# A change to a kernel

A Trainium2 kernel in raw Bass. Each change is traced through the code before it is run; then its result is given, and at the end why.

## The inputs

From the reference program:

~~~python
D_MODEL = 1024
BATCH = 1
SEQ = 256
DEPTH = 2
N_MIXERS = 2
N_RET_LAYERS = (DEPTH + 1) // 2
N_CONV_LAYERS = DEPTH // 2
RET_HEADS = D_MODEL // 256
RET_QK_DIM = D_MODEL // RET_HEADS
RET_V_DIM = 2 * D_MODEL // RET_HEADS
RET_CHUNK = 128
ROPE_BASE = 10000.0
CONV_WIDTH = 31
FF_DIM = 7 * D_MODEL // 2
N_EXPERTS = 8
TOP_K = 2
EPS = 1e-6
kernel_name = "hybrid_retention_conformer_moe"
_drawn_inputs = setup_inputs
def setup_inputs(seed: int = 0) -> dict:
    key = jax.random.key(seed)
    ks = jax.random.split(key, 20)
    f32 = jnp.float32
    D, F, E = D_MODEL, FF_DIM, N_EXPERTS
    ret_in = 2 * RET_HEADS * RET_QK_DIM + 2 * RET_HEADS * RET_V_DIM
    ret_v = RET_HEADS * RET_V_DIM
    def nrm(k, shape, fan_in):
        return jax.random.normal(k, shape, f32) * (fan_in ** -0.5)
    def gain(k, shape):
        return 1.0 + 0.02 * jax.random.normal(k, shape, f32)
    def bias(k, shape):
        return 0.02 * jax.random.normal(k, shape, f32)
    return {
        "x": jax.random.normal(ks[0], (BATCH, SEQ, D), f32),
        "positions": jnp.broadcast_to(jnp.arange(SEQ, dtype=jnp.int32)[None, :], (BATCH, SEQ)),
        "norm_mix_g": gain(ks[1], (DEPTH, D)),
        "norm_ffn_g": gain(ks[2], (DEPTH, D)),
        "final_norm_g": gain(ks[3], (D,)),
        "ret_w_in": nrm(ks[4], (N_RET_LAYERS, D, ret_in), D),
        "ret_w_out": nrm(ks[5], (N_RET_LAYERS, ret_v, D), ret_v),
        "conv_w_pw1": nrm(ks[6], (N_CONV_LAYERS, D, 2 * D), D),
        "conv_b_pw1": bias(ks[7], (N_CONV_LAYERS, 2 * D)),
        "conv_w_dw": nrm(ks[8], (N_CONV_LAYERS, CONV_WIDTH, D), CONV_WIDTH),
        "conv_b_dw": bias(ks[9], (N_CONV_LAYERS, D)),
        "conv_ln_g": gain(ks[10], (N_CONV_LAYERS, D)),
        "conv_ln_b": bias(ks[11], (N_CONV_LAYERS, D)),
        "conv_w_pw2": nrm(ks[12], (N_CONV_LAYERS, D, D), D),
        "conv_b_pw2": bias(ks[13], (N_CONV_LAYERS, D)),
        "ffn_w_gu": nrm(ks[14], (N_RET_LAYERS, D, 2 * F), D),
        "ffn_w_down": nrm(ks[15], (N_RET_LAYERS, F, D), F),
        "moe_w_router": nrm(ks[16], (N_CONV_LAYERS, D, E), D),
        "moe_w_gu": nrm(ks[17], (N_CONV_LAYERS, E, D, 2 * F), D),
        "moe_w_down": nrm(ks[18], (N_CONV_LAYERS, E, F, D), F),
    }
def setup_inputs(seed=0):
    import zlib
    import numpy as np
    out = dict(_drawn_inputs(seed))
    spreads = {}
    factors = {'final_norm_g': 9.07,
     'conv_b_pw1': 3.942,
     'conv_ln_g': 2.844,
     'conv_ln_b': 6.661,
     'conv_b_pw2': 4.827}
    for name, (base, spread) in spreads.items():
        noise = np.random.default_rng([zlib.crc32(name.encode()), seed]).standard_normal(out[name].shape)
        drawn = base * np.exp(spread * noise) if base else spread * noise
        out[name] = __import__('jax').numpy.asarray(drawn.astype(out[name].dtype))
    for name, factor in factors.items():
        out[name] = (out[name] * factor).astype(out[name].dtype)
    return out
~~~

## The kernel

This version passes the check below. Parts that the changes do not touch are left out, as marked.

~~~python
import numpy as np
import concourse.bass as bass
from concourse import mybir
from contextlib import ExitStack
SEQ, D, P = 256, 1024, 128
TILES = SEQ // P
HEADS, DQK, DV = 4, 256, 512
FF, NE = 3584, 8
TAPS = 31
EPS = 1e-6
BANK = 512
DC = D // P
RAW, SPLIT = 6, 3
BLK = 2048
STEPS = FF // BANK
STEP_BLOCKS = 6
B_OUT = 2 * (6 * D // BANK)
B_FFN = B_OUT + 2 * D // 256
B_PW1 = B_FFN + STEPS * STEP_BLOCKS
# ... lines 20 to 30 stand in the diff
S_MAIN = STEPS + SOLO * STEPS
MIXED = 8
ROUND = STEPS + 2
def trunk(nc, x, positions, norm_mix_g, norm_ffn_g, final_norm_g, ret_w_in, ret_w_out, conv_w_pw1,
          conv_b_pw1, conv_w_dw, conv_b_dw, conv_ln_g, conv_ln_b, conv_w_pw2, conv_b_pw2, ffn_w_gu,
          ffn_w_down, moe_w_router, moe_w_gu, moe_w_down, c_mats, c_freq, c_decay, c_route, out):
# ... lines 37 to 39 left out
    with ctx:
        ctx.enter_context(nc.allow_non_contiguous_dma(reason="small vectors"))
        cursor = [(nc.sbuf_base + 63) // 64 * 64]
        def at(name, shape, dt, where=None):
            size = int(np.prod(shape[1:])) * 4
            off = cursor[0] if where is None else where
            if where is None:
                cursor[0] += (size + 63) // 64 * 64
            assert off + size <= nc.sbuf_usable_end, (name, off + size)
            return nc.alloc_sbuf_tensor_at(name, shape, dt, offset=off)
# ... lines 50 to 53 left out
        z_at = cursor[0]
        z = at("z", [P, TILES, D], f32)
        xt_at = cursor[0]
        xx = at("xx", [P, DC, TILES, 2 * P], f32r)
        xh, xl, xmix = xx[:, :, :, 0:P], xx[:, :, :, P:2 * P], xx[:, :, :, HALF:HALF + P]
        gains_at = cursor[0]
        gains = at("gains", [P, 2, D], f32)
        mats = at("mats", [P, 6, P], f32)
        ident, earlier, ones, iota, fold, share = (mats[:, i, :] for i in range(6))
        small = at("small", [48, P], f32)
        smallT = at("smallT", [P, 48], f32)
# ... lines 65 to 70 stand in the diff
        mhalf = at("mhalf", [P, 8], f32)
        stage_at = cursor[0]
        o_at = stage_at
        one_row = at("one_row", [1, P], f32, o_at)
        qk = at("qk", [P, 2, TILES, D], f32, o_at)
        o = at("o", [P, HEADS, TILES, DV], f32, o_at)
        qT = at("qT", [P, 2 * HEADS, SEQ], f32, xt_at)
        kT = at("kT", [P, 2 * HEADS, SEQ], f32, xt_at + 8192)
        oTl = at("oTl", [P, 16, SEQ], f32r, xt_at)
        v_at = o_at + 16384
        v = at("v", [P, HEADS, TILES, DV], f32, v_at)
        oTh = at("oTh", [P, 16, SEQ], f32r, v_at)
# ... lines 83 to 87 left out
        S = at("S", [P, 2, 384], f32, r_at + 8192)
# ... lines 89 to 95 left out
        hT = at("hT", [P, 4, TILES, 2 * P], f32r, stage_at)
        hTh, hTl, hTmix = hT[:, :, :, 0:P], hT[:, :, :, P:2 * P], hT[:, :, :, HALF:HALF + P]
        sgate = at("sgate", [P, TILES, BANK], f32, stage_at + 8192)
        hid = at("hid", [P, TILES, BANK], f32, stage_at + 12288)
        gate_in, up_in = sgate[:, 0, :], hid[:, 0, :]
        gateT = sgate[:, 1, 0:2 * P].rearrange("p (c n) -> p c n", c=4)
        hidT = hid[:, 1, 0:2 * P].rearrange("p (c n) -> p c n", c=4)
# ... lines 103 to 114 stand in the diff
        hT32 = at("hT32", [P, DC, SEQ], f32, conv_at + 16384)
        m_at = conv_at + 24576
        yh = at("yh", [P, 2, D], f32r, m_at)
        yl = at("yl", [P, 2, D], f32r, m_at + 8192)
        spare = [at("spare0", [P, BLK], f32, m_at), at("spare1", [P, BLK], f32, conv_at + 8192),
                 at("spare2", [P, BLK], f32, m_at + 8192), at("spare3", [P, BLK], f32, conv_at + 16384)]
        ring = raw + spare
        onehot = at("onehot", [P, TILES, 2 * P], f32r, m_at + 16384)
        onehotT = at("onehotT", [P, 2, SEQ], f32r, m_at + 18432)
        identr = at("identr", [P, P], f32r, m_at + 20480)
        wr = at("wr", [P, DC, NE], f32, m_at + 20992)
# ... lines 126 to 130 left out
        lgT = at("lgT", [NE, SEQ], f32, m_at + 21632)
# ... lines 132 to 139 left out
        z_rows = nc.dram_tensor("z_rows", (SEQ + 1, D), f32, kind="Internal").ap()
        table = nc.dram_tensor("slot_table", (2 * NE * P, 1), f32, kind="Internal").ap()
        by_slot = table.rearrange("(p n) o -> p (n o)", p=P)
        xg = at("xg", [P, 4, D], f32, conv_at)
# ... lines 144 to 148 left out
        both = at("both", [P, TILES], f32, m_at + 21760)
# ... lines 150 to 165 left out
        bank = [ctx.enter_context(nc.psum_tensor(f"bank{i}", [P, BANK], f32)) for i in range(8)]
        def sem(name):
            return ctx.enter_context(nc.semaphore(name))
# ... lines 169 to 172 left out
        pe_done = sem("pe_done")
        whi_read = sem("whi_read")
        L = {n: sem(f"ld_{n}") for n in ("x0", "x1", "pos", "gain0", "gain1", "gain2", "gain3", "gain4", "mats", "ident",
# ... lines 176 to 182 left out
        z_done = sem("z_done")
# ... lines 184 to 205 left out
        hid_done = sem("hid_done")
        hT_ps = sem("hT_ps")
        hTh_done = sem("hTh_done")
        hTl_done = sem("hTl_done")
        small_ps = sem("small_ps")
# ... lines 211 to 217 stand in the diff
        pad_set = sem("pad_set")
        y_done = sem("y_done")
        mu_ps = sem("mu_ps")
        yc_done = sem("yc_done")
        sq_done = sem("sq_done")
# ... lines 223 to 290 left out
        scat_ps = sem("scat_ps")
        dve_seq = sem("dve_seq")
        act_seq = sem("act_seq")
        out_done = sem("out_done")
        QKT = [6, 7, 0, 1, 2, 3, 4, 5]
# ... lines 296 to 306 stand in the diff
        SCAT_LAST = [bank[0], bank[2], bank[4], bank[5]]
        SIDE_BANKS = [bank[1], bank[3]]
        SIDE_DOWN = [[bank[6], bank[7]], [bank[1], bank[3]]]
        SCAT_SIDE = [bank[6], bank[7], bank[1], bank[3]]
        SIDE_ROWS = [b[:, :].rearrange("p (c t n) -> p c t n", c=2, t=2) for b in SCAT_SIDE]
# ... lines 312 to 319 left out
        def landings(block, six=0):
            place = home(block, six)
            split_in_two = sum(home(b) == place for b in range(B_PW1, min(B_PW2, block + 1)))
            if isinstance(six, int) and block < B_MOE + MOE_BLOCKS:
                return sum(home(b) == place for b in range(block + 1)) + split_in_two
            count = block // RAW + 1 + split_in_two
            if block >= B_MOE:
                first = range(B_MOE, B_MOE + MOE_BLOCKS)
                count += sum(home(b) == place for b in first) - sum(b % RAW == place for b in first)
# ... lines 329 to 331 left out
        def steps_of(part):
            each = (STEPS - 1) // PARTS
            return range(part * each, (part + 1) * each)
# ... lines 335 to 351 left out
        def _(sp):
            for t in range(TILES):
                sp.dma_start(res[:, t, :], x[0, t * P:(t + 1) * P, :]).then_inc(L[f"x{t}"], 16)
# ... lines 355 to 372 left out
            for n in range(12):
                for half in range(2):
                    load(2 * n + half, cols(ret_w_in[0], half, n * BANK))
                if n == 0:
                    sp.dma_start(posi[:, :], positions[0].rearrange("(t p) -> p t", p=P)).then_inc(L["pos"], 16)
                    sp.dma_start(freq[:, :], c_freq.partition_broadcast(P)).then_inc(L["freq"], 16)
                    for i, w in enumerate((conv_b_dw, conv_ln_g, conv_ln_b)):
                        sp.dma_start(small[i * DC:(i + 1) * DC, :], w[0].rearrange("(c p) -> c p", p=P)).then_inc(L["small"], 16)
                    sp.dma_start(small[3 * DC:5 * DC, :], conv_b_pw1[0].rearrange("(c p) -> c p", p=P)).then_inc(L["small"], 16)
                    sp.dma_start(small[5 * DC:6 * DC, :], norm_ffn_g[1].rearrange("(c p) -> c p", p=P)).then_inc(L["small"], 16)
                    sp.dma_start(wdw[:, :, :], conv_w_dw[0].rearrange("k (c p) -> (k c) p", p=P)
                                 .rearrange("(a r) p -> r a p", a=2)).then_inc(L["wdw"], 16)
# ... lines 385 to 463 left out
            for t in range(TILES):
                for h in range(2):
                    sp.wait_ge(z_done, 16 + 2 * t + h + 1)
                    cols = slice(h * BANK, (h + 1) * BANK)
# ... lines 468 to 470 left out
        def _(pool):
# ... lines 472 to 479 left out
            root(0)
            for h in range(HEADS):
                pool.wait_ge(gr_var, h + 1)
                nc.gpsimd.tensor_tensor(gr[:, 1, 2 * h:2 * h + 2], gr[:, 0, 2 * h:2 * h + 2], mhalf[:, 0:2],
                                        ALU.pow).then_inc(gr_rstd, 1)
# ... lines 485 to 490 stand in the diff
            nc.gpsimd.memset(rk[:, 5, 0, :], 0.0).then_inc(moe_set, 1)
            nc.gpsimd.memset(fill[:, :], float(SEQ)).then_inc(fill_set, 1)
            nc.gpsimd.memset(tot[:, 0:1], 0.0).then_inc(yh_done, 2)
            nc.gpsimd.memset(tot[:, 1:2], 0.0).then_inc(yl_done, 2)
            nc.gpsimd.memset(tot[:, 2:3], 0.0).then_inc(scat_ps, 2)
# ... lines 496 to 499 left out
            def build_onehot(dst, place):
                for h in range(2):
                    for n in range(2 * TILES):
                        at_ = n % 2 * P + h * HALF
                        last = nc.gpsimd.tensor_scalar(dst[:, n // 2, at_:at_ + HALF], iota[:, h * HALF:(h + 1) * HALF],
# ... lines 505 to 507 left out
            def own(ins):
                seq[0] += 1
                ins.then_inc(pool_seq, 1)
                pool.wait_ge(pool_seq, seq[0])
            pool.wait_ge(fill_set, 1)
            nc.gpsimd.dma_start(by_slot, fill[:, :]).then_inc(table_set, 16)
            nc.gpsimd.dma_start(z_rows[SEQ:SEQ + 1, :].rearrange("o (a n) -> (o a) n", a=2),
# ... lines 515 to 553 left out
            for h in range(2):
                nc.gpsimd.dma_start(flat[1][h * HALF:(h + 1) * HALF, :], by_slot[0:HALF, :]).then_inc(table_read, 16)
# ... lines 556 to 584 left out
        def _(act):
            seq = [0]
            def own(ins):
                seq[0] += 1
                ins.then_inc(act_seq, 1)
                act.wait_ge(act_seq, seq[0])
            act.dma_start(mats[:, 0, :], c_mats[:, 0, :]).then_inc(L["ident"], 16)
            act.dma_start(gains[0:1, 0, :], norm_mix_g[0:1, :]).then_inc(L["gain0"], 16)
            act.dma_start(mats[:, 1:6, :], c_mats[:, 1:6, :]).then_inc(L["mats"], 16)
            def squares(k, tiles=range(TILES)):
                for t in tiles:
                    if k == 0:
                        act.wait_ge(L[f"x{t}"], 16)
# ... lines 598 to 602 left out
            def hi(base, six=0):
                base, six = absolute(base, six)
                place = home(base, six)
                act.wait_ge(landed_in[place], 16 * landings(base, six) + 16 * six)
                if base >= SPLIT:
                    act.wait_ge(whi_read, base - SPLIT + 1 + 6 * six)
                    act.wait_ge(lo_done, base - SPLIT + 1 + 6 * six)
                nc.scalar.activation(whi[base % SPLIT][:, :], ring[place][:, :], ACT.Copy).then_inc(hi_done, 1)
            def xh_evac(k, tiles=range(TILES)):
                for t in tiles:
                    for q in range(2):
                        act.wait_ge(zT_done, 4 * k + 2 * t + q + 1)
                        nc.scalar.activation(xh[:, 4 * q:4 * q + 4, t, :],
                                             bank[2 * t + q][:, :].rearrange("p (c n) -> p c n", c=4),
                                             ACT.Copy).then_inc(xh_done, 1)
# ... lines 618 to 621 left out
            act.dma_start(gains[:, 1, :], norm_ffn_g[0].partition_broadcast(P)).then_inc(L["gain1"], 16)
            act.dma_start(decay[:, :, :], c_decay).then_inc(L["decay"], 16)
            hi(1)
            def vg(n):
                act.wait_ge(pe_done, 2 * n + 2)
# ... lines 627 to 632 left out
            for n in range(1, 12):
                hi(2 * n)
                hi(2 * n + 1)
                if n == 1:
                    act.wait_ge(small_ps, 1)
                    nc.scalar.activation(smallT[:, :], bank[4][:, 256:304], ACT.Copy).then_inc(small_sb, 1)
                    nc.scalar.activation(wdwT[:, :], bank[4][:, 0:248], ACT.Copy).then_inc(small_sb, 1)
# ... lines 640 to 647 left out
            for h in range(HEADS):
                act.wait_ge(qkT_done, 2 * h + 1)
                nc.scalar.activation(qT[:, 2 * h:2 * h + 2, :], bank[QKT[2 * h]][:, :].rearrange("p (c n) -> p c n", c=2),
                                     ACT.Copy).then_inc(qTc, 1)
            def gate(h):
                for t in range(TILES):
                    act.wait_ge(o_free, 2 * h + t + 1)
                    act.wait_ge(gr_rstd, h + 1)
                    nc.scalar.activation(o[:, h, t, :], o[:, h, t, :], ACT.Copy,
                                         scale=gr[:, 1, 2 * h + t:2 * h + t + 1]).then_inc(gated, 1)
            def oTh_evac(h):
                for t in range(TILES):
                    act.wait_ge(oT_ps, 2 * h + t + 1)
                    nc.scalar.activation(oTh[:, 4 * h:4 * h + 4, t * P:(t + 1) * P],
                                         bank[6 + t][:, :].rearrange("p (c n) -> p c n", c=4), ACT.Copy).then_inc(oTh_done, 1)
# ... lines 663 to 677 left out
            act.wait_ge(z_done, 4)
            act.dma_start(gains[:, 0, :], norm_mix_g[1].partition_broadcast(P)).then_inc(L["gain2"], 16)
# ... lines 680 to 683 left out
            act.dma_start(gains[:, 1, :], norm_ffn_g[1].partition_broadcast(P)).then_inc(L["gain3"], 16)
            def silu(s, before, tiles, scaled=False):
                act.wait_ge(pe_done, before)
# ... lines 687 to 695 left out
            def hTh_evac(s, tiles):
                act.wait_ge(hT_ps, 2 * s)
                for t in range(tiles):
                    last = nc.scalar.activation(hTh[:, :, t, :],
                                                bank[2 + t][:, :].rearrange("p (c n) -> p c n", c=4), ACT.Copy)
# ... lines 701 to 710 left out
            hi(B_FFN + 2)
            hi(B_FFN + 3)
            hi(B_FFN + 4)
            silu(None, B_FFN + 2, TILES, True)
            hi(B_FFN + 5)
            hTh_evac(1, TILES)
            hi(B_FFN + 6)
            hi(B_FFN + 7)
            hi(B_FFN + 8)
            silu(1, B_FFN + 6, TILES, True)
            hi(B_FFN + 9)
            with act.Fori(0, STEPS - 2) as i:
                step(B_FFN + 10, i + 2, i)
# ... lines 724 to 775 stand in the diff
                nc.scalar.activation(sq[:, c, :], y[:, c, :], ACT.Square).then_inc(sq_done, 1)
            for t in range(TILES):
                act.wait_ge(lnr_done, 1)
                nc.scalar.activation(diag[:, t, :], ident, ACT.Copy, scale=lnv[:, 1, t:t + 1]).then_inc(lnd_done, 1)
            for c in range(DC):
                act.wait_ge(yn_done, c + 1)
                own(nc.scalar.activation(y[:, c, :], y[:, c, :], ACT.Silu, bias=smallT[:, 2 * DC + c:2 * DC + c + 1],
                                         scale=smallT[:, DC + c:DC + c + 1]))
                nc.scalar.activation(xh[:, c, :, :], y[:, c, :].rearrange("p (t n) -> p t n", t=TILES), ACT.Copy).then_inc(vh_done, 1)
            hi(B_PW2 + 3)
            hi(B_MOE)
            hi(B_MOE + 1)
            for t in range(TILES):
# ... lines 789 to 791 left out
                nc.scalar.activation(hT32[:, 0:4, t * P:(t + 1) * P],
                                     bank[2 * t][:, :].rearrange("p (c n) -> p c n", c=4), ACT.Copy).then_inc(hT32_done, 1)
            squares(3, (1,))
            for t in range(TILES):
                act.wait_ge(lgT_ps, t + 1)
                nc.scalar.activation(lgT[:, t * P:(t + 1) * P], bank[4 + t][0:NE, 0:P], ACT.Copy).then_inc(lgT_done, 1)
            for t in range(TILES):
                act.wait_ge(z_done, 12 + 2 * t + 2)
                act.wait_ge(rstd_done, 6 + t + 1)
                nc.scalar.activation(z[:, t, :], z[:, t, :], ACT.Copy, scale=rstd[:, t:t + 1]).then_inc(zn_done, 1)
            hi(B_MOE + 2)
            nc.scalar.activation(identr[:, :], ident, ACT.Copy).then_inc(identr_done, 1)
            act.wait_ge(lg_max, 1)
            nc.scalar.activation(rk[:, 0, :, :], rk[:, 7, :, :], ACT.Exp).then_inc(ex_done, 1)
            nc.scalar.activation(warm[:, 0:1], smallT[:, 0:1], ACT.Silu)
# ... lines 807 to 809 left out
            def xh_gathered(e, banks=bank):
                for q in range(2):
                    act.wait_ge(gather_ps, 2 * e + q + 1)
                    nc.scalar.activation(xh[:, 4 * q:4 * q + 4, 0, :], banks[q][:, :].rearrange("p (c n) -> p c n", c=4),
                                         ACT.Copy).then_inc(xeh_done, 1)
# ... lines 815 to 820 left out
            def ohT_evac(e, tiles):
                act.wait_ge(ohT_ps, e + 1)
                nc.scalar.activation(onehotT[:, 0:tiles, :],
                                     bank[6][:, 0:tiles * SEQ].rearrange("p (s n) -> p s n", s=tiles),
                                     ACT.Copy).then_inc(ohT_done, 1)
            def y_hi(used):
                act.wait_ge(pe_done, used)
                for n in range(2):
                    nc.scalar.activation(yh[:, 0, n * BANK:(n + 1) * BANK], DOWN[0][n][:, :], ACT.Copy).then_inc(yh_done, 1)
            def y_hi2(used):
                act.wait_ge(pe_done, used)
# ... lines 832 to 860 left out
            def gate_out(s, before):
                act.wait_ge(pe_done, before)
                act.wait_ge(hid_done, 2 * s)
                act.wait_ge(hT_ps, 2 * s)
                nc.scalar.activation(gate_in, bank[0][:, :], ACT.Copy).then_inc(silu_done, 1)
            def up_out(before):
                act.wait_ge(pe_done, before)
                nc.scalar.activation(up_in, bank[2][:, :], ACT.Copy).then_inc(hid_done, 1)
# ... lines 869 to 872 left out
            def hidT_hi(s):
                act.wait_ge(hid_done, 2 * s)
                nc.scalar.activation(hT[:, :, 0, HALF:P], hidT, ACT.Copy).then_inc(hTh_done, 1)
# ... lines 876 to 901 left out
            def side_gates_out(before):
                act.wait_ge(pe_done, before)
                nc.scalar.activation(side_hid[:, 1, :], SIDE_BANKS[1][:, :], ACT.Copy).then_inc(gate1_out, 1)
# ... lines 905 to 914 left out
            def hidden_hi(s, kind):
                if kind == FEW:
                    act.wait_ge(hid_done, hids(s))
                    nc.scalar.activation(hT[:, :, 0, HALF:P], hidT, ACT.Copy).then_inc(hTh_done, 1)
                else:
                    hTh_evac(s, 1)
            def gates(s, before, kind):
                act.wait_ge(pe_done, before)
                act.wait_ge(hid_done, hids(s))
                if kind == FEW:
                    act.wait_ge(hT_ps, 2 * s)
                    nc.scalar.activation(gate_in, bank[0][:, :], ACT.Copy).then_inc(silu_done, 1)
                else:
                    nc.scalar.activation(sgate[:, 0, :], bank[0][:, :], ACT.Silu).then_inc(silu_done, 3)
            def ups(s, before, kind):
                if kind == FEW:
                    up_out(before)
                    act.wait_ge(hT_ps, 2 * s + 1)
                    nc.scalar.activation(gate_sum, halves_of(bank[0])[0], ACT.Copy).then_inc(silu_done, 1)
# ... lines 934 to 939 left out
            def turned(s, kind):
                if kind == FEW:
# ... lines 942 to 944 left out
                    nc.scalar.activation(up_sum, halves_of(bank[2])[0], ACT.Copy).then_inc(hid_done, 1)
# ... lines 946 to 986 left out
            def side_y_hi():
                act.wait_ge(side_done, 1)
                act.wait_ge(tile1_free, 2 * MAINS)
                for n in range(2):
                    nc.scalar.activation(yh[:, 0, n * BANK:(n + 1) * BANK], SIDE_DOWN[0][n][:, :], ACT.Copy).then_inc(yh_done, 1)
                nc.scalar.activation(yh[:, 1, :], acc[:, :], ACT.Copy).then_inc(side_yh_done, 1)
# ... lines 993 to 1001 left out
            def main_onehotT_out(i):
                act.wait_ge(ohT_ps, i + SOLO + 1)
                nc.scalar.activation(onehotT[:, 0, :], bank[3][:, 0:SEQ], ACT.Copy).then_inc(ohT_done, 1)
# ... lines 1005 to 1072 left out
            nc.scalar.activation(onehotT[:, 0, :], bank[5][:, 0:SEQ], ACT.Copy).then_inc(ohT_done, 1)
            act.wait_ge(side_ohT_ps, 1)
            nc.scalar.activation(side_onehotT[:, :, :], bank[4][:, :].rearrange("p (s n) -> p s n", s=2),
                                 ACT.Copy).then_inc(side_ohT_done, 1)
            act.wait_ge(side_gather_ps, 1)
            for q in range(4):
                for t, xb in enumerate((xb0, xb1)):
                    nc.scalar.activation(xb[:, 2 * q:2 * q + 2, 0:P], SIDE_ROWS[q][:, :, t, :],
                                         ACT.Copy).then_inc(side_xh_done, 1)
# ... lines 1082 to 1104 left out
            act.wait_ge(pe_done, B_MOE + MOE_BLOCKS * NE)
            for n in range(2):
                nc.scalar.activation(last_yh[:, n * BANK:(n + 1) * BANK], DOWN[0][n][:, :], ACT.Copy).then_inc(yh_done, 1)
            squares(4)
        @block.vector
        def _(dve):
            seq = [0]
            def own(ins):
                seq[0] += 1
                ins.then_inc(dve_seq, 1)
                dve.wait_ge(dve_seq, seq[0])
            def lo(base, six=0):
                base, six = absolute(base, six)
                dve.wait_ge(hi_done, base + 1 + 6 * six)
                if base >= SPLIT:
                    dve.wait_ge(pe_done, base - SPLIT + 1 + 6 * six)
# ... lines 1121 to 1125 left out
            def normalise(k, t, halves=(0, 1)):
                dve.wait_ge(L[f"gain{k}"], 16)
                dve.wait_ge(rstd_done, 2 * k + t + 1)
                for h in halves:
                    cols = slice(h * BANK, (h + 1) * BANK)
                    nc.vector.scalar_tensor_tensor(z[:, t, cols], res[:, t, cols], rstd[:, t:t + 1],
                                                   gains[:, k % 2, cols], ALU.mult, ALU.mult).then_inc(z_done, 1)
# ... lines 1133 to 1146 left out
            def normalise_first(t):
                dve.wait_ge(gain_ps, 1)
                dve.wait_ge(rstd_done, t + 1)
                for h in range(2):
                    cols = slice(h * BANK, (h + 1) * BANK)
                    nc.vector.scalar_tensor_tensor(z[:, t, cols], res[:, t, cols], rstd[:, t:t + 1],
                                                   bank[4 + h][:, :], ALU.mult, ALU.mult).then_inc(z_done, 1)
# ... lines 1154 to 1161 left out
            dve.wait_ge(L["pos"], 16)
            dve.wait_ge(L["freq"], 16)
# ... lines 1164 to 1182 left out
            def rope(n):
                dve.wait_ge(pe_done, 2 * n + 2)
# ... lines 1185 to 1213 left out
            dve.wait_ge(L["decay"], 16)
# ... lines 1215 to 1259 left out
            def residual(n, used, banks=DOWN):
                for t in range(TILES):
                    if t == 0:
                        dve.wait_ge(half_down, n)
                    else:
                        dve.wait_ge(pe_done, used)
# ... lines 1266 to 1279 left out
            def times_gain(k, t):
                dve.wait_ge(L[f"gain{k}"], 16)
                dve.wait_ge(res_done, 2 * k - 1 + t)
                for h in range(2):
                    cols = slice(h * BANK, (h + 1) * BANK)
                    nc.vector.tensor_tensor(z[:, t, cols], res[:, t, cols], gains[:, k % 2, cols], ALU.mult).then_inc(z_done, 1)
# ... lines 1286 to 1289 left out
            dve.wait_ge(pe_done, B_FFN)
# ... lines 1291 to 1296 left out
            def hidden_scaled(s, used):
                dve.wait_ge(pe_done, used)
# ... lines 1299 to 1303 left out
            def hidden(s, used, tiles):
                dve.wait_ge(pe_done, used)
# ... lines 1306 to 1322 left out
            def vl(c):
                dve.wait_ge(vh_done, c + 1)
                nc.vector.tensor_tensor(xl[:, c, :, :], y[:, c, :].rearrange("p (t n) -> p t n", t=TILES),
                                        xh[:, c, :, :].bitcast(f32), ALU.subtract).then_inc(vl_done, 1)
            for b in range(2, 6):
# ... lines 1328 to 1336 stand in the diff
            lo(B_PW1 - 2)
            hTl_evac(STEPS, TILES)
            lo(B_PW1 - 1)
            lo(B_PW1)
            residual(2, B_PW1)
            xl_evac(2)
            for b in range(1, 4):
                lo(B_PW1 + b)
            dve.wait_ge(small_sb, 2)
            dve.wait_ge(pad_set, 1)
            def glu(q):
# ... lines 1348 to 1355 stand in the diff
            def tap(c, k):
                if k:
                    dve.wait_ge(tap_seq, done[c])
                else:
                    dve.wait_ge(u_done, c + 1)
                w = wdwT[:, k * DC + c:k * DC + c + 1]
                if k == 0:
                    ins = nc.vector.tensor_scalar(y[:, c, :], uT[:, c, 0:SEQ], w, smallT[:, c:c + 1], ALU.mult, ALU.add)
                else:
                    ins = nc.vector.scalar_tensor_tensor(y[:, c, :], uT[:, c, k:k + SEQ], w, y[:, c, :], ALU.mult, ALU.add)
                ins.then_inc(tap_seq, 1)
                count[0] += 1
                done[c] = count[0]
            glu(0)
            lo(B_PW1 + 4)
            for k in range(7):
                if k == 4:
                    lo(B_PW1 + 5)
                tap(0, k)
                tap(1, k)
            glu(1)
            lo(B_PW1 + 6)
            for k in range(5):
                if k == 3:
                    lo(B_PW1 + 7)
                tap(0, 7 + k)
                tap(2, k)
                tap(1, 7 + k)
                tap(3, k)
            glu(2)
            for k in range(8):
                tap(0, 12 + k)
                tap(1, 12 + k)
                tap(2, 5 + k)
            glu(3)
# ... lines 1391 to 1409 stand in the diff
                                    ALU.mult).then_inc(wr_done, 1)
            dve.wait_ge(mu_ps, 1)
            for c in range(DC):
                nc.vector.tensor_tensor(y[:, c, :], y[:, c, :], bank[0][:, 0:SEQ], ALU.subtract).then_inc(yc_done, 1)
            dve.wait_ge(var_ps, 1)
# ... lines 1415 to 1418 left out
            for c in range(DC):
                nc.vector.tensor_tensor(y[:, c, :], y[:, c, :], bank[3][:, 0:SEQ], ALU.mult).then_inc(yn_done, 1)
                if c >= 2:
                    vl(c - 2)
                if c in (4, 6):
                    lo(B_PW2 + c // 2 - 1)
            for c in range(DC - 2, DC):
                vl(c)
            lo(B_PW2 + 3)
            dve.wait_ge(L["bias2"], 16)
            for t in range(TILES):
                last = nc.vector.tensor_tensor(res[:, t, :], res[:, t, :], bias2[:, :], ALU.add)
# ... lines 1431 to 1435 left out
            dve.wait_ge(pe_done, B_MOE)
# ... lines 1437 to 1445 left out
            dve.wait_ge(L["route"], 16)
# ... lines 1447 to 1528 left out
            def shares():
# ... lines 1530 to 1645 left out
            def main_hidden(s, used, kind):
                if kind == FULL:
                    dve.wait_ge(pe_done, used)
# ... lines 1649 to 1655 left out
            def side_hidden(n, used):
                dve.wait_ge(pe_done, used)
# ... lines 1658 to 1873 left out
        def _(pe):
# ... lines 1875 to 1889 left out
            def columns(base, acc, half, ready=None, tiles=TILES, six=0):
# ... lines 1891 to 1899 left out
                last.then_inc(pe_done, 1)
            def rows(base, ah, al, first_chunk, start, stop, six=0, banks=DOWN):
# ... lines 1902 to 1928 left out
                low(1).then_inc(pe_done, 1)
# ... lines 1930 to 1937 left out
            def expert_gates(base, half, need, six):
                pe.wait_ge(hi_done, base + 1 + 6 * six)
                with pe.If(need < 1):
                    block_columns(base, bank[0], half, 0, HALF_FULL, six, final=True).then_inc(pe_done, 1)
                with pe.Else():
                    with pe.If(need > 1):
                        block_columns(base, bank[1], half, 1, FULL, six)
                    block_columns(base, bank[0], half, 0, FULL, six, final=True).then_inc(pe_done, 1)
            def expert_ups(base, half, need, six):
                pe.wait_ge(hi_done, base + 1 + 6 * six)
                with pe.If(need < 1):
                    block_columns(base, bank[2], half, 0, HALF_FULL, six, final=True).then_inc(pe_done, 1)
                with pe.Else():
# ... lines 1951 to 1955 left out
                    block_columns(base, bank[2], half, 0, FULL, six, final=True).then_inc(pe_done, 1)
# ... lines 1957 to 1981 left out
            def expert_rows(base, first_chunk, stop, need, six):
                pe.wait_ge(hi_done, base + 1 + 6 * six)
                with pe.If(need < 1):
                    block_rows(base, first_chunk, stop, 0, HALF_FULL, six, final=True).then_inc(pe_done, 1)
                with pe.Else():
# ... lines 1987 to 1991 left out
                    block_rows(base, first_chunk, stop, 0, FULL, six, final=True).then_inc(pe_done, 1)
            def turn(k):
                for t in range(TILES):
                    for c in range(DC):
                        if c % 4 == 0:
                            pe.wait_ge(z_done, 4 * k + 2 * t + c // 4 + 1)
# ... lines 1998 to 2002 left out
            pe.wait_ge(L["gain0"], 16)
# ... lines 2004 to 2007 left out
            pe.wait_ge(L["ident"], 16)
            turn(0)
            for n in range(3):
# ... lines 2011 to 2014 left out
                if n == 0:
                    pe.wait_ge(L["mats"], 16)
                    pe.wait_ge(L["wdw"], 16)
                    pe.wait_ge(L["small"], 80)
                    for a in range(2):
                        nc.tensor.transpose(bank[4][:, a * 124:(a + 1) * 124], wdw[:, a, :], ident[0:124, 0:124])
                    nc.tensor.transpose(bank[4][:, 256:304], small[:, :], ident[0:48, 0:48]).then_inc(small_ps, 1)
# ... lines 2022 to 2048 left out
            def values(h):
# ... lines 2050 to 2064 left out
                nc.tensor.matmul(dst[:, :], S[:, h % 2, SEQ:384], v[:, h, 1, :], start=False, stop=True).then_inc(o_ps, 1)
# ... lines 2066 to 2164 left out
            def channels(q, half):
                base = B_PW1 + 2 * q + half
                acc = [bank[pw1_bank(q) + m][:, 0:SEQ].rearrange("p (t n) -> p t n", t=TILES) for m in range(4)]
# ... lines 2168 to 2182 left out
                for m in range(4):
                    for c in range(4):
                        kc, wl = 4 * half + c, wlo[base % SPLIT][:, c * BANK + m * P:c * BANK + (m + 1) * P]
                        last = nc.tensor.matmul(acc[m], wl, xh[:, kc, :, :], start=False, stop=kc == DC - 1)
                last.then_inc(pe_done, 1)
            for q in range(4):
                if q >= 2:
                    pe.wait_ge(u_done, 2 * q - 2)
                for half in range(2):
# ... lines 2192 to 2218 stand in the diff
                    last = nc.tensor.matmul(bank[1 + t][:, 0:1], sq[:, c, t * P:(t + 1) * P], share[:, 0:1],
                                            start=c == 0, stop=c == DC - 1)
            last.then_inc(var_ps, 1)
            for t in range(TILES):
                pe.wait_ge(lnd_done, t + 1)
                last = nc.tensor.matmul(bank[3][:, t * P:(t + 1) * P], ones, diag[:, t, :], start=True, stop=True)
            last.then_inc(lnb_ps, 1)
            for r in range(4):
                base = B_PW2 + r
                pe.wait_ge(hi_done, base + 1)
                for c in range(2):
                    kc = 2 * r + c
                    for part, ready in ((xh, vh_done), (xl, vl_done)):
                        pe.wait_ge(ready, kc + 1)
                        for t in range(TILES):
                            for n in range(2):
                                last = nc.tensor.matmul(DOWN[t][n][:, :], part[:, kc, t, :],
# ... lines 2236 to 2247 left out
                last.then_inc(pe_done, 1)
# ... lines 2249 to 2308 left out
            def scatter(e, tiles, banks=SCAT, back=onehotT, halves=(0, 1)):
                for n in halves:
                    cols = slice(n * BANK, (n + 1) * BANK)
                    pe.wait_ge(yl_done, 2 * e + n + 1)
                    for t in range(TILES):
                        for s in range(tiles):
                            dst, where = banks[2 * t + n][:, :], back[:, s, t * P:(t + 1) * P]
# ... lines 2316 to 2329 left out
            def opening_gates(e, need):
                six = STEPS * e
                for half in range(2):
# ... lines 2333 to 2335 left out
                    with pe.If(need < 1):
                        block_columns(base, bank[0], half, 0, HALF_FULL, six, final=True).then_inc(pe_done, 1)
                    with pe.Else():
                        with pe.If(need > 1):
                            block_columns(base, bank[0], half, 0, FULL, six)
                        with pe.Else():
                            block_columns(base, bank[0], half, 0, FULL, six, final=True).then_inc(pe_done, 1)
            def expert(e, need):
# ... lines 2344 to 2354 left out
                with pe.If(need > 1):
                    pe.wait_ge(xel2_done, wide_before(pe, e) + 1)
                    gates_first(1, six).then_inc(pe_done, 2)
# ... lines 2358 to 2411 left out
            def main_columns(base, dst, half, need, six):
                pe.wait_ge(hi_done, base + 1 + 6 * six)
                with pe.If(need < 1):
                    block_columns(base, dst, half, 0, HALF_FULL, six, final=True).then_inc(pe_done, 1)
                with pe.Else():
                    block_columns(base, dst, half, 0, FULL, six, final=True).then_inc(pe_done, 1)
# ... lines 2418 to 2429 left out
            def main_rows(base, first_chunk, stop, need, six):
                pe.wait_ge(hi_done, base + 1 + 6 * six)
                with pe.If(need < 1):
                    block_rows(base, first_chunk, stop, 0, HALF_FULL, six, final=True).then_inc(pe_done, 1)
                with pe.Else():
                    block_rows(base, first_chunk, stop, 0, FULL, six, final=True).then_inc(pe_done, 1)
# ... lines 2436 to 2454 left out
            def side_columns(base, half, need, six):
# ... lines 2456 to 2466 left out
                columns_lo(base, SIDE_BANKS[0], half, 2, FULL).then_inc(pe_done, 1)
            def side_fold(need, n):
                pe.wait_ge(gate1_out, n)
                with pe.If(need > 2):
                    nc.tensor.matmul(SIDE_BANKS[1][:, :], ident, side_hid[:, 1, :], start=True, stop=True).then_inc(gate1_ps, 1)
                with pe.Else():
                    nc.tensor.matmul(SIDE_BANKS[1][:, :], fold, side_hid[:, 1, :], start=True, stop=True).then_inc(gate1_ps, 1)
# ... lines 2474 to 2480 left out
            def side_rows(base, r, need, six):
# ... lines 2482 to 2496 left out
                rows_lo(base, 2 * r, False, 0, FULL, SIDE_DOWN, side_hT).then_inc(pe_done, 1)
# ... lines 2498 to 2638 left out
~~~

## The check

Each version is built for the chip and then run in the instruction-level simulator with its race detector on. The run must end, and the outputs must be finite and agree with the reference within bounds. A version can fail by a data race, a semaphore race, a deadlock, NaN or inf, wrong values, a read of memory that it has not written, or a refusal by the build. The simulator fills memory that was never written with NaN and refuses most reads of bytes that still belong to an earlier tile. The race detector takes semaphore waits and drains, with what follows from them, as order. Queue order serves between TensorE's matmuls and transposes, except in the row-tile case below; on another engine it does not order a compute instruction's write after an earlier compute instruction's read, whatever the distance. It also counts as data races, when nothing orders them, two engines on one PSUM bank and 32-partition quadrant, reads included; two matmuls from different row tiles of one tiling mode into one bank and quadrant; and two Pool instructions in which different Q7 cores both read or both write the same 16 partitions, the cores being counted from each operand's start partition. A wait on an engine's compute instruction covers its earlier compute instructions. Most reads of SBUF or PSUM bytes last written under another tensor's name are refused, padding included.

## Change 1, to the kernel above

~~~diff
--- before.py
+++ after.py
@@ -20,11 +20,15 @@
 B_PW2 = B_PW1 + 8
 B_MOE = B_PW2 + 4
 PAD = TAPS - 1
+PHASE = (PAD + SEQ) // 2
 FULL, HALF_FULL = 1, 2
 FEW, WIDE = 3, 4
 MOE_BLOCKS = STEPS * STEP_BLOCKS
 HALF = P // 2
-VECTOR_CHUNKS = 5
+VECTOR_CHUNKS = 4
+GROUPS = 2 * (DC - VECTOR_CHUNKS)
+EARLY_GROUPS = 5
+SHIFTS = (TAPS + 1) // 2
 QUARTER = D // 4
 SOLO, MAINS, SIDE = 3, 4, 7
 B_MAIN = B_MOE + SOLO * MOE_BLOCKS
@@ -65,6 +69,7 @@
         wdw = at("wdw", [124, 2, P], f32)
         wdwT = at("wdwT", [P, TAPS * DC], f32)
         ss = at("ss", [P, 2], f32)
+        group_bias = at("group_bias", [P, GROUPS], f32, cursor[0] - 32)
         ms = at("ms", [P, 2], f32)
         rstd = at("rstd", [P, 2], f32)
         lnv = at("lnv", [P, 2, 2], f32)
@@ -103,12 +108,19 @@
         gate_sum = sgate[:, 1, 2 * P:4 * P].rearrange("p (c n) -> p c n", c=4)
         up_sum = hid[:, 1, 2 * P:4 * P].rearrange("p (c n) -> p c n", c=4)
         conv_at = stage_at + 16384
-        sig = at("sig", [P, 4, SEQ], f32, conv_at)
+        sig_tiles = [at("sig0", [P, 2, SEQ], f32, stage_at + 8192),
+                     at("sig1", [P, 2, SEQ], f32, conv_at + 24576 + 16384)]
         y = at("y", [P, DC, SEQ], f32, z_at)
         sq = at("sq", [P, DC, SEQ], f32, conv_at + 8192)
         unread = at("unread", [P, TILES, D], f32, conv_at + 16384)
         unread3 = at("unread3", [P, TILES, D], f32, conv_at)
-        uT = at("uT", [P, DC, PAD + SEQ], f32, conv_at + 16384)
+        uT = at("uT", [P, VECTOR_CHUNKS, PAD + SEQ], f32, stage_at + 10240)
+        most_phases = at("most_phases", [P, GROUPS - 1, PHASE], f32, gains_at)
+        last_phases = at("last_phases", [P, PHASE], f32, stage_at + 14816)
+        phases = [most_phases[:, g, :] for g in range(GROUPS - 1)] + [last_phases[:, :]]
+        group_taps = at("group_taps", [P, GROUPS, TAPS + 1], f32, conv_at + 46208)
+        group_mats = [at(f"group_mats{g}", [P, SHIFTS * P], f32, where) for g, where in enumerate(
+            [conv_at + 32768, conv_at, conv_at + 8192, conv_at + 16384, conv_at + 24576, stage_at, xt_at, xt_at + 8192])]
         bias2 = at("bias2", [P, D], f32, conv_at + 16384 + 9152 + 8192)
         warm = lnv[:, 0, :]
         diag = at("diag", [P, 8, P], f32, stage_at + 8192)
@@ -211,7 +223,9 @@
         small_sb = sem("small_sb")
         sig_done = sem("sig_done")
         u_done = sem("u_done")
-        diag_done = sem("diag_done")
+        early_mats = sem("early_mats")
+        late_mats = sem("late_mats")
+        phases_done = sem("phases_done")
         tap_done = sem("tap_done")
         tap_seq = sem("tap_seq")
         y_pe = sem("y_pe")
@@ -296,11 +310,10 @@
         OB = [0, 2, 0, 0]
         DOWN_R = [[bank[2], bank[3]], [bank[4], bank[5]]]
         DOWN = [[bank[4], bank[5]], [bank[6], bank[7]]]
-        PE_TAPS = [(c, k) for c in range(VECTOR_CHUNKS, DC) for k in range(TAPS)]
         def pw1_bank(q):
             return 4 * ((q + 1) % 2)
-        def taps_to(chunk):
-            return sum(c <= chunk for c, k in PE_TAPS)
+        def sig(c):
+            return sig_tiles[c % 4 // 2][:, c % 2, :]
         SCAT = bank[4:8]
         SCAT_MAIN = [bank[1], bank[4], bank[3], bank[5]]
         ROWS_MAIN = [bank[0], bank[2]]
@@ -485,6 +498,9 @@
             root(1)
             root(2)
             nc.gpsimd.memset(uT[:, :, 0:PAD], 0.0).then_inc(pad_set, 1)
+            pool.wait_ge(z_done, 12)
+            for g in range(GROUPS):
+                nc.gpsimd.memset(phases[g][:, 0:PAD // 2], 0.0).then_inc(pad_set, 1)
             nc.gpsimd.memset(zeros[:, :].bitcast(f32), 0.0).then_inc(moe_set, 1)
             nc.gpsimd.memset(onehotT[:, :, :].bitcast(f32), 0.0).then_inc(moe_set, 1)
             nc.gpsimd.memset(comb[:, :, 0:1], 0.0).then_inc(moe_set, 1)
@@ -724,52 +740,73 @@
             hi(B_PW1 - 2)
             hTh_evac(STEPS, TILES)
             hi(B_PW1 - 1)
-            act.dma_start(bias2[:, :], conv_b_pw2[0].partition_broadcast(P)).then_inc(L["bias2"], 16)
             hi(B_PW1)
             squares(2)
             hi(B_PW1 + 1)
             xh_evac(2)
             act.dma_start(wr[:, :, :], moe_w_router[0].rearrange("(c p) e -> p c e", p=P)).then_inc(L["wr"], 16)
             act.dma_start(route[:, :], c_route.partition_broadcast(P)).then_inc(L["route"], 16)
-            act.wait_ge(z_done, 12)
-            act.dma_start(gains[:, 0, :], final_norm_g.partition_broadcast(P)).then_inc(L["gain4"], 16)
             def gate_sigmoid(q):
                 act.wait_ge(pe_done, B_PW1 + 2 * q + 2)
                 for m in range(2):
                     c = 2 * q + m
-                    nc.scalar.activation(sig[:, c % 4, :], bank[pw1_bank(q) + 2 + m][:, 0:SEQ], ACT.Sigmoid,
+                    nc.scalar.activation(sig(c), bank[pw1_bank(q) + 2 + m][:, 0:SEQ], ACT.Sigmoid,
                                          bias=smallT[:, 4 * DC + c:4 * DC + c + 1]).then_inc(sig_done, 1)
+            def group_mat(g, shares=(0, TAPS + 1)):
+                for j in range(*shares):
+                    last = nc.scalar.activation(group_mats[g][:, j * HALF:(j + 1) * HALF], fold[:, 0:HALF], ACT.Copy,
+                                                scale=group_taps[:, g, j:j + 1])
+                if shares[1] == TAPS + 1:
+                    last.then_inc(late_mats, 1)
+            def split_phases(c):
+                act.wait_ge(u_done, c + 1)
+                act.wait_ge(pad_set, GROUPS + 1)
+                for h in range(2):
+                    g = 2 * (c - VECTOR_CHUNKS) + h
+                    for r in range(2):
+                        last = nc.scalar.activation(phases[g][r * HALF:(r + 1) * HALF, PAD // 2:PHASE],
+                                                    y[h * HALF:(h + 1) * HALF, c, r:SEQ:2], ACT.Copy)
+                last.then_inc(phases_done, 1)
+            def tap_out(c):
+                for h in range(2):
+                    g = 2 * (c - VECTOR_CHUNKS) + h
+                    act.wait_ge(tap_done, g + 1)
+                    for part in range(2):
+                        lanes = slice(part * HALF, (part + 1) * HALF)
+                        last = nc.scalar.activation(y[h * HALF:(h + 1) * HALF, c, 1 - part:SEQ:2],
+                                                    bank[c][lanes, h * P:(h + 1) * P], ACT.Identity,
+                                                    bias=group_bias[lanes, g:g + 1])
+                last.then_inc(y_pe, 1)
             hi(B_PW1 + 2)
             hi(B_PW1 + 3)
             hi(B_PW1 + 4)
             gate_sigmoid(0)
+            act.wait_ge(early_mats, EARLY_GROUPS)
+            group_mat(5, (0, 8))
             hi(B_PW1 + 5)
+            group_mat(5, (8, 16))
             hi(B_PW1 + 6)
             gate_sigmoid(1)
+            group_mat(5, (16, 24))
             hi(B_PW1 + 7)
-            def build(m):
-                c, k = PE_TAPS[m]
-                if m >= 8:
-                    act.wait_ge(tap_done, m - 7)
-                nc.scalar.activation(diag[:, m % 8, :], ident, ACT.Copy,
-                                     scale=wdwT[:, k * DC + c:k * DC + c + 1]).then_inc(diag_done, 1)
-            def tap_out(c):
-                act.wait_ge(tap_done, taps_to(c))
-                nc.scalar.activation(y[:, c, :], bank[c][:, 0:SEQ], ACT.Identity,
-                                     bias=smallT[:, c:c + 1]).then_inc(y_pe, 1)
-            for m in range(8):
-                build(m)
+            group_mat(5, (24, TAPS + 1))
             gate_sigmoid(2)
             hi(B_PW2)
+            split_phases(4)
+            split_phases(5)
             gate_sigmoid(3)
-            for m in range(8, len(PE_TAPS)):
-                build(m)
-                c, k = PE_TAPS[m]
-                if k == 10 and c < 7:
-                    hi(B_PW2 + c - VECTOR_CHUNKS + 1)
-                if k == 8 and c > VECTOR_CHUNKS:
-                    tap_out(c - 1)
+            group_mat(6)
+            split_phases(6)
+            split_phases(7)
+            group_mat(7)
+            tap_out(4)
+            act.dma_start(bias2[:, :], conv_b_pw2[0].partition_broadcast(P)).then_inc(L["bias2"], 16)
+            hi(B_PW2 + 1)
+            tap_out(5)
+            hi(B_PW2 + 2)
+            tap_out(6)
             tap_out(7)
+            act.dma_start(gains[:, 0, :], final_norm_g.partition_broadcast(P)).then_inc(L["gain4"], 16)
             nc.scalar.activation(warm[:, 0:1], smallT[:, 0:1], ACT.Silu)
             for c in range(DC):
                 act.wait_ge(yc_done, c + 1)
@@ -1328,9 +1365,29 @@
                 lo(B_FFN + b)
                 if b == 4:
                     hidden_scaled(0, B_FFN + 4)
+            def group_tables():
+                for h in range(2):
+                    of = slice(h * HALF, (h + 1) * HALF)
+                    for r in range(2):
+                        lanes = slice(r * HALF, (r + 1) * HALF)
+                        nc.vector.tensor_copy(
+                            group_taps[lanes, h:GROUPS:2, 1 - r:TAPS + 1 - r],
+                            wdwT[of, :].rearrange("p (k c) -> p c k", c=DC)[:, VECTOR_CHUNKS:DC, :])
+                        nc.vector.tensor_copy(group_bias[lanes, h:GROUPS:2], smallT[of, VECTOR_CHUNKS:DC])
+                nc.vector.memset(group_taps[0:HALF, :, 0:1], 0.0)
+                own(nc.vector.memset(group_taps[HALF:P, :, TAPS:TAPS + 1], 0.0))
+            def early_mat(g):
+                nc.vector.tensor_tensor(group_mats[g][:, :].rearrange("p (j n) -> p j n", n=HALF),
+                                        fold[:, 0:HALF].unsqueeze(1).to_broadcast([P, TAPS + 1, HALF]),
+                                        group_taps[:, g, :].unsqueeze(2).to_broadcast([P, TAPS + 1, HALF]),
+                                        ALU.mult).then_inc(early_mats, 1)
+            dve.wait_ge(pe_done, B_FFN)
+            group_tables()
+            early_mat(0)
             hTl_evac(1, TILES)
             for b in range(6, 10):
                 lo(B_FFN + b)
+                early_mat(b - 5)
             hidden_scaled(1, B_FFN + 8)
             with dve.Fori(0, STEPS - 2) as i:
                 step(B_FFN + 10, i + 2, i)
@@ -1348,8 +1405,9 @@
                 for m in range(2):
                     c = 2 * q + m
                     dve.wait_ge(sig_done, c + 1)
-                    nc.vector.scalar_tensor_tensor(uT[:, c, PAD:PAD + SEQ], bank[pw1_bank(q) + m][:, 0:SEQ],
-                                                   smallT[:, 3 * DC + c:3 * DC + c + 1], sig[:, c % 4, :],
+                    u = uT[:, c, PAD:PAD + SEQ] if c < VECTOR_CHUNKS else y[:, c, :]
+                    nc.vector.scalar_tensor_tensor(u, bank[pw1_bank(q) + m][:, 0:SEQ],
+                                                   smallT[:, 3 * DC + c:3 * DC + c + 1], sig(c),
                                                    ALU.add, ALU.mult).then_inc(u_done, 1)
             done = [0] * VECTOR_CHUNKS
             count = [0]
@@ -1391,19 +1449,14 @@
             for k in range(11):
                 tap(0, 20 + k)
                 tap(1, 20 + k)
-                if k < 3:
-                    tap(2, 13 + k)
+                if k < 1:
+                    tap(2, 13)
                 else:
-                    tap(3, 2 + k)
-            for k in range(15):
-                tap(4, 2 * k)
-                tap(2, 16 + k)
-                tap(4, 2 * k + 1)
-                tap(3, 13 + k)
-            tap(3, 28)
-            tap(4, 30)
-            tap(3, 29)
-            tap(3, 30)
+                    tap(3, 4 + k)
+            for k in range(16):
+                tap(2, 14 + k)
+                tap(3, 15 + k)
+            tap(2, 30)
             lo(B_PW2)
             dve.wait_ge(L["wr"], 16)
             nc.vector.tensor_tensor(wr[:, :, :], wr[:, :, :], smallT[:, 5 * DC:6 * DC].unsqueeze(2).to_broadcast([P, DC, NE]),
@@ -2192,27 +2245,27 @@
                     channels(q, half)
             def mean_sum(c, first, last):
                 return nc.tensor.matmul(bank[0][:, 0:SEQ], share, y[:, c, :], start=first, stop=last)
-            pe.wait_ge(pad_set, 1)
-            for m, (c, k) in enumerate(PE_TAPS):
-                if k == 0:
-                    pe.wait_ge(u_done, c + 1)
-                if (c, k) == (7, 12):
-                    pe.wait_ge(u_done, 8)
-                    pe.wait_ge(tap_seq, 91)
-                    mean_sum(0, True, False)
-                    mean_sum(1, False, False)
-                    for n in range(2):
-                        pe.wait_ge(y_pe, n + 1)
-                        mean_sum(VECTOR_CHUNKS + n, False, False)
-                pe.wait_ge(diag_done, m + 1)
-                last = nc.tensor.matmul(bank[c][:, 0:SEQ], diag[:, m % 8, :], uT[:, c, k:k + SEQ],
-                                        start=k == 0, stop=k == TAPS - 1)
+            for g in range(GROUPS):
+                c, h = VECTOR_CHUNKS + g // 2, g % 2
+                pe.wait_ge(phases_done, g // 2 + 1)
+                if g < EARLY_GROUPS:
+                    pe.wait_ge(early_mats, g + 1)
+                else:
+                    pe.wait_ge(late_mats, g - EARLY_GROUPS + 1)
+                for m in range(SHIFTS):
+                    last = nc.tensor.matmul(bank[c][:, h * P:(h + 1) * P], group_mats[g][:, m * P:(m + 1) * P],
+                                            phases[g][:, m:m + P], start=m == 0, stop=m == SHIFTS - 1)
                 last.then_inc(tap_done, 1)
+            pe.wait_ge(u_done, 8)
+            pe.wait_ge(tap_seq, 91)
+            mean_sum(0, True, False)
+            mean_sum(1, False, False)
+            for n in range(DC - VECTOR_CHUNKS):
+                pe.wait_ge(y_pe, n + 1)
+                mean_sum(VECTOR_CHUNKS + n, False, False)
             pe.wait_ge(tap_seq, TAPS * VECTOR_CHUNKS)
-            for c in range(2, VECTOR_CHUNKS):
-                mean_sum(c, False, False)
-            pe.wait_ge(y_pe, 3)
-            mean_sum(7, False, True).then_inc(mu_ps, 1)
+            mean_sum(2, False, False)
+            mean_sum(3, False, True).then_inc(mu_ps, 1)
             for c in range(DC):
                 pe.wait_ge(sq_done, c + 1)
                 for t in range(TILES):
~~~

### Trace

1. The diff, hunk by hunk.
 - Constants: VECTOR_CHUNKS 5 to 4, GROUPS = 8, EARLY_GROUPS = 5, SHIFTS = 16, PHASE = 143.
 - `group_bias`, 32 B, at `cursor[0] - 32`.
 - `sig` becomes two 2048 B tiles; `uT` shrinks to four chunks; `most_phases`, `last_phases`, `group_taps` and eight 8192 B `group_mats` are placed over older regions.
 - Semaphores: `diag_done` goes; `early_mats`, `late_mats`, `phases_done` come.
 - Pool: waits `z_done` 12 and clears eight phase pads.
 - ACT: `group_mat`, `split_phases` and a new `tap_out` replace the diagonal builds; the bias2 and gain4 loads move later.
 - DVE: `group_tables`, `early_mat`; `glu` writes `y` for chunks 4 to 7; the tap order changes.
 - PE: 8 groups of 16 matmuls into banks 4 to 7, then the mean sums.

2. Space. `ss` is 8 B in a 64 B slot, so `cursor[0] - 32` lies in its unused last half. `most_phases` takes 7 × 572 = 4004 B, inside the 4096 B of `gains[:, 0, :]`, so `gains[:, 1, :]` (gain3) survives. `uT` runs from stage+10240 to 14816 and `last_phases` to 15388, below stage+16384. Sig0 ends at stage+10240, where `uT` begins. The new tensors are disjoint here.

3. Is the arithmetic right? Lane half r holds tap j-(1-r) in column j. Matrix m, output half `part` has j = 2m+part, so the tap is 2m+part-1+r. The phase read is padded input 2(i+m)+r, so the output time is 2i+1-part. `tap_out` writes `1 - part:SEQ:2`. These agree, and j = 0 for r = 0 and j = 31 for r = 1 are zeroed. The contents of `fold` are in an input not printed; its 64-column fold use is consistent with this.

4. Early matrices. `dve.wait_ge(pe_done, B_FFN)` puts them after layer 0's attention reads of oTh at conv_at. `smallT` and `wdwT` come from ACT copies that precede `hi` instructions DVE has already waited on. `fold` was loaded before the PE's `L["mats"]` wait, and `pe_done` carries that. `group_tables` ends in `own`, so its in-order writes are seen before `early_mat`. Their operands are SBUF f32 on DVE, which is legal.

5. Late matrices. Group 5 overwrites hT at stage_at after `gate_sigmoid(0)` has waited `pe_done` B_PW1+2, past the FFN's reads. Groups 6 and 7 overwrite xx after `gate_sigmoid(3)` has waited B_PW1+8, so all `channels` matmuls are finished. `act.wait_ge(early_mats, 5)` covers the reads of `group_taps`.

6. Phases. `pad_set` reaches 1 + 8 = 9, the wait is `GROUPS + 1`. `split_phases(4)` waits `u_done` 5, chunk 7 waits 8. `tap_out` later overwrites the `y` that `split_phases` read; the chain `phases_done`, PE, `tap_done` orders it. The gain4 load follows `tap_out(7)`, hence `tap_done` 8, when every phase has been consumed. The bias2 load lands in group matrix 0's bytes, after `tap_out(4)` waited `tap_done` 2.

7. Tap counts. Chunk 2: 0–4, 5–12, 13, 14–29, 30. Chunk 3: 0–4, 5–14, 15–30. Each is 31. Chunks 0 and 1 are complete at increment 14+20+24+32 = 90; the PE waits 91, enough. The full wait is 124 = 31 × 4.

8. Deadlock? `hi(B_PW2 + 1)` asks `lo_done` for B_PW2-1 blocks and `hi(B_PW2 + 2)` for B_PW2 blocks, all produced before `lo(B_PW2)`. `tap_out` depends on PE groups that depend only on earlier ACT work. No cycle appears.

9. Banks entering the groups. Banks 4 to 7 last belong to q = 2: `glu(2)` reads 4 and 5 before `u_done` 5 and 6, which `phases_done` 1 and 2 carry; ACT's `gate_sigmoid(2)` precedes every `split_phases`. Bank 0 is reused only after `u_done` 8. These are ordered.

10. Banks leaving the groups. Groups g = 0 and g = 1 both write `bank[c][:, h * P:(h + 1) * P]` with c = 4: columns 0–127, then 128–255, on all 128 partitions. `tap_out(4)`, at h = 0, does `act.wait_ge(tap_done, g + 1)`, that is ≥ 1, and reads `bank[4][lanes, 0:128]`, lanes 0–63 then 64–127. Does anything hold group 1 back until that read ends? On the PE, g = 1 waits `phases_done` 1 and `early_mats` 2, neither issued after the read. Does anything make ACT know that group 1 has finished? The wait of 2 comes only at h = 1, after the h = 0 reads. From `gate_sigmoid(0)` to `tap_out(4)`, ACT waits on `pe_done`, `early_mats`, `u_done`, `pad_set` and `hi`'s semaphores, and no count it waits for there depends on group 1. So a read and a write by two engines in one bank and every quadrant have no order.

11. The other chunks. Chunk 5 reads bank 5 at `tap_done` ≥ 3 while g = 3 writes it; chunk 6 at ≥ 5 against g = 5; chunk 7 at ≥ 7 against g = 7. `late_mats` releases g = 7 before `tap_out(4)` starts, so ACT's later queue order gives no cover, and between `tap_out(6)` and `tap_out(7)` nothing waits for 8. Disjoint columns do not help: the Trainium skill's PSUM page says that collisions go by bank and 32-partition quadrant, whichever bytes are touched. The removed code had one wait per chunk, `taps_to(c)`, covering the whole bank before reading.

12. Weighing. Space, arithmetic, counts and lifetimes close in the printed lines. In time, ACT may arrive late enough at chunk 4 for group 1 to be done, but the wait value establishes only the first group. The forecast is a data race on PSUM banks 4 to 7, between ACT's first-half read and the PE's second-half matmuls; values would otherwise come out right.

Verdict before the run: it fails with a data race (chance of passing: 14 in 100).

### Result

The version failed with a data race.

~~~text
PsumBankConflict: PSUM bank conflict (core 0): Activation READ(bank4) and the earlier PE WRITE(bank4) both use PSUM bank 4, partitions 0-31, and nothing orders them: the earlier instruction is PE instruction #2393 and engine Activation is only synchronized with PE instructions through #2377.
Prior Instruction I-9299 :  PE Matmult out=[dt.float32@bank4_set+128:[[512, 128], [1, 128]]] in=[dt.float32@most_phases_106_set+158:[[1001, 128], [1, 128]], dt.float32@group_mats1_110_set+1920:[[2048, 128], [1, 128]]] start_tensor_calc=False stop_tensor_calc=True tile_size=(128, 128) tile_position=(0, 0)  update:S[tap_done]++1
Current Instruction I-2006 : ACT Activation wait:S[tap_done]>=1 out=[dt.float32@y_101_set+1025:[[2048, 64], [2, 128]]] in=[dt.float32@bank4_set:[[512, 64], [1, 128]], dt.float32@group_bias_71_set:[[8, 64], [1, 1]], 1, 0] func=ActivationFunctionType.Identity 
~~~

## Trying a fix

Steps 10 and 11 found this. PE #2393, updating `tap_done`, is the last matmul of group 1 into bank 4; the Activation read waits only `tap_done` >= 1, which covers the PE through #2377, group 0's end, 16 matmuls earlier. Each chunk's first read must wait for both of its groups; `tap_out` serves chunks 4 to 7.

~~~diff
--- before.py
+++ after.py
@@ -771,5 +771,5 @@
                 for h in range(2):
                     g = 2 * (c - VECTOR_CHUNKS) + h
-                    act.wait_ge(tap_done, g + 1)
+                    act.wait_ge(tap_done, g - h + 2)
                     for part in range(2):
                         lanes = slice(part * HALF, (part + 1) * HALF)
~~~

Both halves now wait for 2, 4, 6 or 8, the count after the chunk's second group, so no matmul into that bank remains when ACT reads it. The total of 8 is reachable: all `split_phases` and `group_mat` calls precede `tap_out(4)`, and the groups need nothing from `tap_out`. The bias2 and gain4 loads keep their cover. The remaining risk is an overlap with a left-out tile or load that the first error hid. Chance of passing: 86 in 100.

The patched version passed the check.

The run confirms that waiting for both groups of a chunk removes the race and that no second fault lay behind it in the simulator; the patched version was not run on a chip. The patch cures the fault for all four chunks through `tap_out`. It gives up only the overlap of a chunk's first-half read with its second group's matmuls. At h = 1 the wait has its old value. The try's "must wait for both of its groups" is too strict: holding each chunk's second group on the PE until the first-half read has ended would also order the two.

## Why change 1 failed

The deciding rule is in the check and on the Trainium skill's PSUM page: two engines collide by bank and 32-partition quadrant, even at disjoint columns. A count for one group therefore does not free the bank while the next group writes it. Before the change, `act.wait_ge(tap_done, taps_to(c))` held ACT until the chunk's last matmul. A chip would be harmed where the accesses overlap: the page reports `PSUM_COLLISION` and wrong data in colliding reads.

The trace in hindsight. Step 10 decided the case, and step 11 rightly extended it to the other three chunks.

Step 8 is false at "depend only on earlier ACT work": groups 0 to 4 also wait on `early_mats`, which DVE increments in `early_mat`, and every group's phases rest on `u_done` from DVE's `glu`. The conclusion of no deadlock stands.

The patched version settles the doubts on space, arithmetic and lifetimes for the simulator; step 3's contents of `fold` rested on an input not printed.

To carry over. When a change splits one PSUM bank's accumulation into several groups with a semaphore count each, check that a reader on another engine is ordered against every group that writes that bank and quadrant, not merely against the one that writes the columns it reads: either it waits for the last group, or the later groups wait until its read has ended.
